# A change to a kernel

A Trainium2 kernel in raw Bass. Each change is traced through the code before it is run; then its result is given, and at the end why.

## The inputs

From the reference program:

~~~python
D_MODEL = 1024
BATCH = 1
SEQ = 512
DEPTH = 1
CTX_LEN = 256
GRID_W = 64
EPS = 1e-6
DN_HEADS = 8
DN_DK = 128
DN_DV = 128
DN_QK = DN_HEADS * DN_DK
DN_V = DN_HEADS * DN_DV
DN_CONV = 3
DN_CHUNK = 64
ATTN_HEADS = 8
ATTN_KV_HEADS = 2
ATTN_GROUP = ATTN_HEADS // ATTN_KV_HEADS
ATTN_DH = 128
ATTN_Q = ATTN_HEADS * ATTN_DH
ATTN_KV = ATTN_KV_HEADS * ATTN_DH
Q_BLOCK = 128
ROPE_THETA = 10000.0
ROPE_FREQS = ATTN_DH // 4
FFN_HIDDEN = 2816
FFN_RES_WEIGHT = 0.5
N_MOD = 9
IN_SIZES = (2 * DN_QK + DN_V, DN_V, 4 * DN_HEADS, ATTN_Q, 2 * ATTN_KV, 2 * D_MODEL)
IN_W = 2 * DN_QK + DN_V + DN_V + 4 * DN_HEADS + ATTN_Q + 2 * ATTN_KV + 2 * D_MODEL
kernel_name = 'hybrid_deltanet_gqa_macaron_prefix_block'
_drawn_inputs = setup_inputs
def setup_inputs(seed: int = 0) -> dict:
    key = jax.random.key(seed)
    ks = jax.random.split(key, 28)
    f32 = jnp.float32
    def nrm(i, shape, std):
        return std * jax.random.normal(ks[i], shape, f32)
    def gain(i, shape):
        return 1.0 + 0.1 * jax.random.normal(ks[i], shape, f32)
    dt = jnp.exp(jax.random.uniform(ks[15], (DEPTH, 2, DN_HEADS), f32, math.log(1e-3), math.log(1e-1)))
    return {
        'x': nrm(0, (BATCH, SEQ, D_MODEL), 1.0),
        'c': nrm(1, (BATCH, D_MODEL), 1.0),
        'ctx': nrm(2, (BATCH, CTX_LEN, D_MODEL), 1.0),
        'c_ctx': nrm(3, (D_MODEL,), 1.0),
        'w_mod': nrm(4, (DEPTH, D_MODEL, N_MOD * D_MODEL), 0.5 * D_MODEL ** -0.5),
        'b_mod': nrm(5, (DEPTH, N_MOD * D_MODEL), 0.01),
        'ffn1_pre': gain(6, (DEPTH, D_MODEL)),
        'ffn1_post': gain(7, (DEPTH, D_MODEL)),
        'ffn1_w_gu': nrm(8, (DEPTH, D_MODEL, 2 * FFN_HIDDEN), D_MODEL ** -0.5),
        'ffn1_w_down': nrm(9, (DEPTH, FFN_HIDDEN, D_MODEL), FFN_HIDDEN ** -0.5),
        'mix_pre': gain(10, (DEPTH, D_MODEL)),
        'mix_post': gain(11, (DEPTH, D_MODEL)),
        'w_in': nrm(12, (DEPTH, D_MODEL, IN_W), D_MODEL ** -0.5),
        'dn_conv': nrm(13, (DEPTH, DN_CONV, 2 * DN_QK + DN_V), DN_CONV ** -0.5),
        'dn_a_log': jnp.log(jax.random.uniform(ks[14], (DEPTH, 2, DN_HEADS), f32, 1.0, 16.0)),
        'dn_dt_bias': dt + jnp.log(-jnp.expm1(-dt)),
        'dn_out_norm': gain(16, (DEPTH, DN_DV)),
        'w_dn_out': nrm(17, (DEPTH, DN_V, D_MODEL), DN_V ** -0.5),
        'attn_q_norm': gain(18, (DEPTH, ATTN_DH)),
        'attn_k_norm': gain(19, (DEPTH, ATTN_DH)),
        'w_attn_out': nrm(20, (DEPTH, ATTN_Q, D_MODEL), ATTN_Q ** -0.5),
        'w_out': nrm(21, (DEPTH, D_MODEL, D_MODEL), D_MODEL ** -0.5),
        'ffn2_pre': gain(22, (DEPTH, D_MODEL)),
        'ffn2_post': gain(23, (DEPTH, D_MODEL)),
        'ffn2_w_gu': nrm(24, (DEPTH, D_MODEL, 2 * FFN_HIDDEN), D_MODEL ** -0.5),
        'ffn2_w_down': nrm(25, (DEPTH, FFN_HIDDEN, D_MODEL), FFN_HIDDEN ** -0.5),
    }
def setup_inputs(seed=0):
    import zlib
    import numpy as np
    out = dict(_drawn_inputs(seed))
    spreads = {}
    factors = {'b_mod': 3.823,
     'ffn1_post': 3.426,
     'attn_q_norm': 8.0,
     'attn_k_norm': 8.0,
     'ffn2_pre': 2.87,
     'ffn2_post': 3.91,
     'dn_out_norm': 3.493}
    for name, (base, spread) in spreads.items():
        noise = np.random.default_rng([zlib.crc32(name.encode()), seed]).standard_normal(out[name].shape)
        drawn = base * np.exp(spread * noise) if base else spread * noise
        out[name] = jnp.asarray(drawn.astype(out[name].dtype))
    for name, factor in factors.items():
        out[name] = (out[name] * factor).astype(out[name].dtype)
    return out
~~~

## The kernel

This version passes the check below. Parts that the changes do not touch are left out, as marked.

~~~python
import numpy as np
import concourse.bass as bass
from concourse import mybir
from concourse.alu_op_type import AluOpType as ALU
from contextlib import ExitStack
ACT = mybir.ActivationFunctionType
AX = mybir.AxisListType
F32 = mybir.dt.float32
F32R = mybir.dt.float32r
P = 128
D = 1024
KT = D // P
CTX, SEQ = 256, 512
T = CTX + SEQ
NC_CTX, NC_X = CTX // P, SEQ // P
NCH = NC_CTX + NC_X
EPS = 1e-6
H = 8
HKV = 2
DH = 128
HID = 2816 // P
FCH = [8, 8, 6]
RING = 4
N_FFN = 2 * HID + 3 * KT
B_FFN1 = 0
B_KV = B_FFN1 + N_FFN
B_Q = B_KV + 5
B_DN = B_Q + H
B_MERGE = B_DN + 4 * H
B_OUT = B_MERGE + 4 * KT
B_FFN2 = B_OUT + KT
NBLK = B_FFN2 + N_FFN
N_MOD = 72
N_MOD0 = 16
DVE_MOD0 = [8, 9, 10, 11, 12, 13]
LEVELS = 7
V_PRE1, V_POST1, V_PREM, V_POSTM, V_PRE2, V_POST2 = range(0, 48, 8)
V_BMOD = 48
V_QN, V_KN, V_DN, V_ALOG, V_DT = range(V_BMOD + N_MOD, V_BMOD + N_MOD + 5)
V_C = V_DT + 1
NV = V_C + 2 * KT
G_CONV, G_BETA, G_GC, G_BEG, G_KD, G_DCY = 0, 9, 21, 33, 45, 57
NG = 69
class Blk:
    def __init__(self, base, it, j):
        at = base + j
        self.n = at + it * 4
        self.raw = at % RING
        self.pair = at % 2
        self.turn = at // 2 + it * 2
        self.load = at // RING + it
        self.base, self.it, self.j = base, it, j
    def ahead(self, d):
        return Blk(self.base, self.it, self.j + d)
def build(nc, W, WMOD, XT, VEC, CONV, CA, CB, OUT, XS, stop=None, dbg=None):
    ctx = ExitStack()
    with ctx:
        base0 = 16512
        def at(name, kb, shape, dt=F32):
            return nc.alloc_sbuf_tensor_at(name, [P] + shape, dt, offset=base0 + int(kb * 1024))
        def sem(name):
            return ctx.enter_context(nc.semaphore(name))
# ... lines 63 to 65 left out
        h_hi = at("h_hi", 32, [KT, T], F32R)
        h_lo = at("h_lo", 56, [KT, T], F32R)
# ... lines 68 to 76 left out
        ident, ones, tri_ge, tri_le, swap = (ca[:, i, :] for i in range(5))
# ... lines 78 to 80 left out
        X = at("X", 100, [KT, T])
        g_hi = at("g_hi", 124, [8, T], F32R)
        g_lo = at("g_lo", 148, [8, T], F32R)
        Y = at("Y", 172, [KT, T])
# ... lines 85 to 109 left out
        q_raw, q_sq, q_rs, q_n = ([b0[:, 0:SEQ], at(f"q_{n}1", 171 + 2 * i, [SEQ])[:]]
                                  for i, (n, b0) in enumerate((("raw", a_raw), ("sq", a_sq), ("rs", a_rs), ("n", a_n))))
# ... lines 112 to 147 left out
        ps = ctx.enter_context(nc.psum_tensor("ps", [P, 8, 512], F32))
        S = {}
        def s(name):
            if name not in S:
                S[name] = sem(name)
            return S[name]
# ... lines 154 to 156 left out
        SQ = {0: 0, 2: 1, 3: 2, 4: 3}
        segs_all = [(0, CTX, 0), (CTX, T, 1)]
        segs_x = [(CTX, T, 1)]
        def bank(blk, seg):
            b = 2 * blk.pair + seg
            return ps[:, b, 0:(CTX, SEQ)[seg]]
        def half(x, lv, odd):
            n = 1 << lv
            return x.rearrange("p c (b e n) -> p c b e n", e=2, n=n)[:, :, :, odd, :]
        def halves(x, lv):
            return x.rearrange("p (c b n) -> p c b n", c=3, n=1 << lv)
        def loop(eng, iters, body, peel=False):
            if iters - peel > 0:
                with eng.Fori(0, iters - peel, 1) as it:
                    body(it)
            if peel:
                body(iters - 1)
        def all_read(eng, blocks):
            for p_ in range(2):
                eng.wait_ge(psum_read[p_], (blocks + 1 - p_) // 2 + 1)
        def ffn_parts(b0):
            b, hid = b0, 0
            for c, n in enumerate(FCH):
                yield "up", b, 2 * n, c, hid
                b += 2 * n
                yield "down", b, KT, c, hid
                b += KT
                hid += n
# ... lines 185 to 202 left out
            def load(n, slot):
                sp.wait_ge(s("w_split"), n - RING + 1)
                sp.dma_start(raw[:, slot], Wv[bass.ds(n, 1)].rearrange("b p k n -> p (b k) n"))\
                  .then_inc(w_loaded[slot], 16)
# ... lines 207 to 222 left out
        def _(g):
# ... lines 224 to 233 left out
            with g.Fori(0, (N_MOD - N_MOD0) // 2 - 1, 1) as it:
                for u in range(2):
                    g.wait_ge(s("mod_part"), it * 2 + (u + 2))
                    g.dma_start(w_mod[:, u], Mv[bass.ds(it * 2 + (N_MOD0 + 2 + u), 1)].rearrange("b p k n -> p (b k) n"))\
                     .then_inc(wmod_loaded[u], 16)
            g.wait_ge(s("mod_part"), N_MOD - N_MOD0 + 1)
            g.wait_ge(s("ss_ready"), 2)
            g.dma_start(cb[:], CB).then_inc(s("cb_loaded"), 16)
            if stop == "ffn1":
                return
            g.wait_ge(s("h_ready"), 2 * KT)
            g.dma_start(XS, X[:, :, CTX:T]).then_inc(s("x_spilled"), 16)
            g.wait_ge(s("x_spilled"), 16)
            def q_copies(it):
                g.wait_ge(s("o_at"), it * 4 + 1)
                for j in range(4):
                    g.wait_ge(s("at_rot"), it * 4 + (j + 3))
                    if j >= 2:
                        g.wait_ge(s("at_s"), it * 16 + 4 * (j - 1))
                    g.tensor_copy(a_q[:, j % 2, :], o_at[:, bass.ds(it * 4 + j, 1), :].rearrange("p a n -> p (a n)"))\
                     .then_inc(s("at_qc"), 1)
# ... lines 255 to 260 left out
            def bc(x):
                return x.unsqueeze(2).to_broadcast([P, x.shape[1], P])
# ... lines 263 to 265 left out
                def level(lv):
                    g.tensor_tensor(d_s[lv % 2][:, 1], d_l[:, 1], masks[:, 1, lv, :].unsqueeze(1).to_broadcast([P, NCH, P]),
                                    ALU.mult).then_inc(s("lvl1"), 1)
# ... lines 269 to 306 left out
        def _(a):
            zero, one, eps, eps_q = (small[:, i:i + 1] for i in range(4))
            def split(b):
                a.wait_ge(w_loaded[b.raw], (b.load + 1) * 16)
                a.activation(w_hi[:, b.pair], raw[:, b.raw], ACT.Copy).then_inc(s("w_hi"), 1)
            def step(b):
                a.wait_ge(s("gemm_done"), b.n + 1)
                if not (isinstance(b.n, int) and b.n + 2 >= NBLK):
                    split(b.ahead(2))
            def read_out(b, dst, seg_list, func=ACT.Copy):
                for lo, hi, sg_ in seg_list:
                    last = a.activation(dst(lo, hi), bank(b, sg_), func)
                last.then_inc(psum_read[b.pair], 1)
            def squares(r, src, lo, ready=None):
                q = SQ[r]
                for k in range(KT):
                    if q or k >= 2:
                        a.wait_ge(s("sq_used"), KT * q + k - 1)
                    if ready is not None:
                        a.wait_ge(s("x_new"), ready + k + 1)
                    a.activation(n_sq[:, k % 2, lo:T], src(k), ACT.Square).then_inc(s("sq_ready"), 1)
            def rstd(r, lo):
                if r in (2, 4):
                    a.wait_ge(s("sq_used"), KT * (SQ[r] + 1))
                else:
                    a.wait_ge(s("ss_ready"), (r + 1) // 2 + 1)
                segs = segs_all if lo == 0 else segs_x
                for l, h_, sg_ in segs:
                    last = a.activation(n_rs[:, l:h_], ps[:, 4 + sg_, 0:h_ - l], ACT.Ln, bias=eps, scale=1.0 / D)
                last.then_inc(s("ln_ready"), 1)
                a.wait_ge(s("ln_ready"), r + 1)
                a.activation(n_rs[:, lo:T], n_rs[:, lo:T], ACT.Exp, scale=-0.5).then_inc(s("rstd"), 1)
            def pre_norm(r, p, lo):
# ... lines 340 to 343 left out
                for k in range(KT):
                    a.wait_ge(s("nrm_ready"), KT * p + k + 1)
                    if k >= 2:
                        a.wait_ge(s("h_ready"), KT * p + k - 1)
                    for l, h_, sg_ in (segs_all if lo == 0 else segs_x):
                        last = a.activation(n_t2[:, k % 2, l:h_], n_t[:, k % 2, l:h_], ACT.Identity,
                                            bias=mod[:, 8 * mi + k, sg_:sg_ + 1], scale=drv[:, 2 * p, k, sg_:sg_ + 1])
                    last.then_inc(s("h_full"), 1)
                    a.wait_ge(s("h_full"), KT * p + k + 1)
                    a.activation(h_hi[:, k, lo:T], n_t2[:, k % 2, lo:T], ACT.Copy).then_inc(s("h_rounded"), 1)
            def ffn(i, b0, seg_list, peel_last):
                lo = seg_list[0][0]
                for kind, b, n, c, hid in ffn_parts(b0):
                    lastpart = peel_last and kind == "down" and c == 2
                    def up(it):
                        for j in range(4):
                            blk = Blk(b, it, j)
                            step(blk)
                            if j % 2 == 0:
                                read_out(blk, lambda l, h_: sg[:, l:h_], seg_list, ACT.Silu)
                            else:
                                a.wait_ge(psum_read[blk.pair], blk.turn + 2)
                                p_ = it * 2 + j // 2
                                a.activation(g_hi[:, bass.ds(p_, 1), lo:T].rearrange("p a n -> p (a n)"), gt[:, lo:T],
                                             ACT.Copy).then_inc(s("g_rounded"), 1)
                    def down(it):
                        for j in range(4):
                            blk = Blk(b, it, j)
                            step(blk)
                            if c == 0:
                                read_out(blk, lambda l, h_: Y[:, bass.ds(it * 4 + j, 1), l:h_].rearrange("p a n -> p (a n)"),
                                         seg_list)
                            if c == len(FCH) - 1:
                                a.wait_ge(psum_read[blk.pair], blk.turn + 2)
                                a.wait_ge(s("ysq_used"), it * 4 + (9 * i + j + 1))
                                a.activation((sg, gt)[j % 2][:, lo:T], Y[:, bass.ds(it * 4 + j, 1), lo:T].rearrange("p a n -> p (a n)"),
                                             ACT.Square).then_inc(s("ysq"), 1)
                    loop(a, n // 4, up if kind == "up" else down, lastpart)
# ... lines 382 to 395 left out
            def item_norm(n, width):
                a.activation(a_sq[:, 0:width], a_raw[:, 0:width], ACT.Square).then_inc(s("at_sq"), 1)
                a.wait_ge(s("at_ss"), n + 1)
                if width == T:
                    a.activation(a_rs[:, 0:CTX], ps[:, 4, 0:CTX], ACT.Ln, bias=eps, scale=1.0 / DH)
                    a.activation(a_rs[:, CTX:T], ps[:, 5, 0:SEQ], ACT.Ln, bias=eps, scale=1.0 / DH).then_inc(s("at_ln"), 1)
                else:
                    a.activation(a_rs[:, 0:SEQ], ps[:, 4, 0:SEQ], ACT.Ln, bias=eps, scale=1.0 / DH).then_inc(s("at_ln"), 1)
                a.wait_ge(s("at_ln"), n + 1)
                a.activation(a_rs[:, 0:width], a_rs[:, 0:width], ACT.Exp, scale=-0.5).then_inc(s("at_rs"), 1)
            for j in range(2):
                blk = Blk(B_KV, 0, j)
                step(blk)
                if j:
                    a.wait_ge(s("at_nrm"), j)
                read_out(blk, lambda l, h_: a_raw[:, l:h_], segs_all)
                a.wait_ge(psum_read[blk.pair], blk.turn + 2)
                item_norm(j, T)
            for j in range(2, 4):
                blk = Blk(B_KV, 0, j)
                step(blk)
                a.wait_ge(s("at_nrm"), 2)
                if j == 3:
                    a.wait_ge(s("at_vt"), 1)
# ... lines 420 to 433 left out
            a.wait_ge(s("ba_gc"), 1)
            a.activation(bgt[:, 1, :], bgt[:, 0, :], ACT.Exp).then_inc(s("ba_x"), 1)
            a.wait_ge(s("ba_gt"), 1)
            for d in range(2):
                a.activation(gall[:, :, G_DCY + 6 * d:G_DCY + 6 * d + 6],
                             ps[:, 6, 96:192].rearrange("p (c e h) -> p e h c", c=NCH, e=2)[:, d], ACT.Exp)\
                 .then_inc(s("ba_x"), 1)
            a.activation(bgt[:, 2, :], bgt[:, 2, :], ACT.Exp).then_inc(s("ba_x"), 1)
            a.wait_ge(s("x_spilled"), 16)
            def q_rstd(n, sl):
                a.wait_ge(s("at_ss"), n + 3)
                a.activation(q_rs[sl], ps[:, 4 + sl, 0:SEQ], ACT.Ln, bias=eps, scale=1.0 / DH).then_inc(s("at_ln"), 1)
                a.wait_ge(s("at_ln"), n + 3)
                a.activation(q_rs[sl], q_rs[sl], ACT.Exp, scale=-0.5).then_inc(s("at_rs"), 1)
            def queries(it):
                for j in range(4):
                    n = it * 4 + j
                    blk = Blk(B_Q, it, j)
                    step(blk)
                    a.wait_ge(s("at_nrm"), n + 1)
                    a.activation(q_raw[j % 2], bank(blk, 1), ACT.Copy).then_inc(psum_read[blk.pair], 1)
                    a.wait_ge(psum_read[blk.pair], blk.turn + 2)
                    a.activation(q_sq[j % 2], q_raw[j % 2], ACT.Square).then_inc(s("at_sq"), 1)
                    if j:
                        q_rstd(it * 4 + (j - 1), (j - 1) % 2)
                q_rstd(it * 4 + 3, 1)
            loop(a, 2, queries)
            a.wait_ge(s("gall"), 1)
            a.wait_ge(s("at_rot"), H + 2)
            def heads(it):
                a.wait_ge(s("o_at"), it * 4 + 1)
                a.activation(a_vc[:], a_v[:, :, bass.ds(it, 1), :].rearrange("p c a n -> p (c a) n"),
                             ACT.Copy).then_inc(s("at_vcur"), 1)
                def evac_pt(i):
                    a.wait_ge(s("at_tr"), it * 16 + (i + 1))
                    t = i % 4
                    a.activation(a_pt[i // 4 % 2][:, :, P * t:P * t + P].rearrange("p (b c) n -> p b c n", b=2),
                                 ps[:, 0:2, 0:384].rearrange("p b (c n) -> p b c n", c=3), ACT.Copy)\
                     .then_inc(s("at_pt"), 1)
                def out_head(j):
                    n = it * 4 + j
                    a.wait_ge(s("at_pv"), n + 1)
                    a.activation(o_at[:, bass.ds(n, 1), :].rearrange("p a n -> p (a n)"), ps[:, 2 + j % 2, 0:SEQ], ACT.Copy)\
                     .then_inc(s("o_at"), 1)
                for i in range(16):
                    t = i % 4
                    a.wait_ge(s("at_max"), it * 16 + (i + 1))
                    a.activation(a_p[:, i % 2, :].rearrange("p (b n) -> p b n", b=2),
                                 ps[:, 4 + 2 * (i % 2):6 + 2 * (i % 2), 0:384],
                                 ACT.Exp, bias=a_m[:, 1, t:t + 1], scale=DH ** -0.5,
                                 accum_out=a_m[:, 2, t:t + 1]).then_inc(s("at_p"), 1)
                    if i:
                        evac_pt(i - 1)
                    if i >= 4 and t == 2:
                        out_head(i // 4 - 1)
                evac_pt(15)
                out_head(3)
# ... lines 491 to 493 left out
            def take(b):
                a.wait_ge(s("gemm_done"), b.n + 1)
                if b.j:
                    a.wait_ge(s("conv"), b.it * 3 + b.j)
                    a.activation(d_up[:, 1:CTX + 1], bank(b, 0), ACT.Copy)
                a.activation(d_up[:, CTX + 3:T + 3], bank(b, 1), ACT.Copy).then_inc(psum_read[b.pair], 1)
                split(b.ahead(2))
# ... lines 501 to 567 left out
            def merge(it):
                for j in range(4):
                    blk = Blk(B_MERGE, it, j)
                    step(blk)
                    dst = (m_a[:], m_s[:, 0, :], m_b[:], m_s[:, 1, :])[j]
                    if j < 2:
                        a.wait_ge(s("merged"), it + 1)
                    if j == 2:
                        a.wait_ge(s("gated"), it * 2 + 1)
                    read_out(blk, lambda l, h_: dst, segs_x, ACT.Sigmoid if j % 2 else ACT.Copy)
                a.wait_ge(s("merged"), it + 2)
                a.activation(m_hi[:, bass.ds(it, 1), :].rearrange("p a n -> p (a n)"), m_b[:], ACT.Copy).then_inc(s("m_rounded"), 1)
            loop(a, KT, merge)
            def out_proj(it):
                for j in range(4):
                    blk = Blk(B_OUT, it, j)
                    step(blk)
                    read_out(blk, lambda l, h_: Y[:, bass.ds(it * 4 + j, 1), l:h_].rearrange("p a n -> p (a n)"), segs_x)
# ... lines 586 to 595 left out
        def _(v):
            def split(b):
                v.wait_ge(s("w_hi"), b.n + 1)
                v.tensor_tensor(w_lo[:, b.pair], raw[:, b.raw], w_hi[:, b.pair].bitcast(F32), ALU.subtract)\
                 .then_inc(s("w_split"), 1)
            def step(b):
                if not (isinstance(b.n, int) and b.n + 2 >= NBLK):
                    split(b.ahead(2))
            def mod_part(done, load, slot):
                v.wait_ge(wmod_loaded[slot], (load + 1) * 16)
                v.wait_ge(s("mod_fold"), done + 1)
                for k in range(KT):
                    for c in range(2):
                        acc = m_part[:, slot, c, :]
                        if k == 0:
                            x = v.tensor_scalar(acc, w_mod[:, slot, k, :], silc[:, k, c:c + 1], None, ALU.mult)
                        else:
                            v.wait_ge(s("mod_acc"), done * 14 + (2 * k + c - 1))
                            x = v.scalar_tensor_tensor(acc, w_mod[:, slot, k, :], silc[:, k, c:c + 1], acc, ALU.mult, ALU.add)
                        if k < KT - 1:
                            x.then_inc(s("mod_acc"), 1)
                x.then_inc(s("mod_part"), 1)
            def mod_sums(u0, u1, bank_):
                bias = vec[:, V_BMOD + u0:V_BMOD + u1].unsqueeze(2).to_broadcast([P, u1 - u0, 2])
                v.tensor_tensor(mod[:, u0:u1, :], ps[:, bank_, 2 * u0:2 * u1].rearrange("p (u c) -> p u c", c=2), bias, ALU.add)\
                 .then_inc(s("mod_out"), 1)
            def derive(i, mi, vcol, add, mul):
                gain = vec[:, vcol:vcol + KT].unsqueeze(2).to_broadcast([P, KT, 2])
                return v.scalar_tensor_tensor(drv[:, i], mod[:, 8 * mi:8 * mi + 8, :], add if add else mul, gain,
                                              ALU.add if add else ALU.mult, ALU.mult)
            def sum_squares(r, lo):
                r = SQ[r]
                for k in range(KT):
                    v.wait_ge(s("sq_ready"), KT * r + k + 1)
                    if k == 0:
                        if r:
                            v.wait_ge(s("sq_used"), KT * r)
                        v.tensor_copy(n_acc[:, lo:T], n_sq[:, 0, lo:T]).then_inc(s("sq_used"), 1)
                    else:
                        v.wait_ge(s("sq_used"), KT * r + k)
                        v.tensor_tensor(n_acc[:, lo:T], n_acc[:, lo:T], n_sq[:, k % 2, lo:T], ALU.add).then_inc(s("sq_used"), 1)
            def pre_norm(r, p, lo):
                v.wait_ge(s("rstd"), r + 1)
                def low(k):
                    v.wait_ge(s("h_rounded"), KT * p + k + 1)
                    v.tensor_tensor(h_lo[:, k, lo:T], n_t2[:, k % 2, lo:T], h_hi[:, k, lo:T].bitcast(F32), ALU.subtract)\
                     .then_inc(s("h_ready"), 1)
                for k in range(KT):
                    if k >= 2:
# ... lines 645 to 649 left out
            def post_norm(r, p, lo):
                v.wait_ge(s("rstd"), r + 1)
                v.wait_ge(s("h_ready"), KT * (p + 1))
                for k in range(KT):
                    if k >= 2:
                        v.wait_ge(s("x_new"), KT * p + k - 1)
                    v.tensor_tensor(n_t[:, k % 2, lo:T], Y[:, k, lo:T], n_rs[:, lo:T], ALU.mult).then_inc(s("yn"), 1)
                    v.wait_ge(s("yn"), KT * p + k + 1)
                    for l, h_, sg_ in (segs_all if lo == 0 else segs_x):
                        last = v.scalar_tensor_tensor(X[:, k, l:h_], n_t[:, k % 2, l:h_], drv[:, 2 * p + 1, k, sg_:sg_ + 1],
                                                      X[:, k, l:h_], ALU.mult, ALU.add)
                    last.then_inc(s("x_new"), 1)
                v.wait_ge(s("x_new"), KT * (p + 1))
            def ffn(i, b0, seg_list, peel_last, mod_from=None):
                lo = seg_list[0][0]
                u0 = mod_from
                pairs = i * HID
                ys = 2 * KT * i
                for kind, b, n, c, hid in ffn_parts(b0):
                    lastpart = peel_last and kind == "down" and c == 2
                    def up(it, b=b, hid=hid, u0=u0):
                        for j in range(4):
                            blk = Blk(b, it, j)
                            if j % 2 == 0:
                                step(blk)
                            else:
                                v.wait_ge(s("gemm_done"), blk.n + 1)
                                v.wait_ge(psum_read[1 - blk.pair], blk.ahead(-1).turn + 2)
                                v.wait_ge(s("g_ready"), it * 2 + (pairs + hid + j // 2 + 1))
                                for l, h_, sg_ in seg_list:
                                    last = v.tensor_tensor(gt[:, l:h_], sg[:, l:h_], bank(blk, sg_), ALU.mult)
                                last.then_inc(psum_read[blk.pair], 1)
                                step(blk)
                                p_ = it * 2 + j // 2
                                v.wait_ge(s("g_rounded"), it * 2 + (pairs + hid + j // 2 + 1))
                                v.tensor_tensor(g_lo[:, bass.ds(p_, 1), lo:T].rearrange("p a n -> p (a n)"), gt[:, lo:T],
                                                g_hi[:, bass.ds(p_, 1), lo:T].rearrange("p a n -> p (a n)").bitcast(F32),
                                                ALU.subtract).then_inc(s("g_ready"), 1)
                            if u0 is not None:
                                mod_part(it * 4 + (u0 + j), it * 2 + (u0 // 2 + j // 2), j % 2)
                    def down(it, b=b, c=c, u0=u0):
                        for j in range(4):
                            blk = Blk(b, it, j)
                            step(blk)
                            if c:
                                v.wait_ge(s("gemm_done"), blk.n + 1)
                                yk = Y[:, bass.ds(it * 4 + j, 1), :].rearrange("p a n -> p (a n)")
                                for l, h_, sg_ in seg_list:
                                    last = v.tensor_tensor(yk[:, l:h_], yk[:, l:h_], bank(blk, sg_), ALU.add)
                                last.then_inc(psum_read[blk.pair], 1)
                            if u0 is not None and j % 2:
                                mod_part(it * 2 + (u0 + j // 2), it + u0 // 2, j // 2)
                            if c == len(FCH) - 1:
                                v.wait_ge(s("ysq"), it * 4 + (KT * i + j + 1))
                                v.wait_ge(s("ysq_used"), it * 4 + (9 * i + j + 2))
                                v.tensor_tensor(y_acc[:, lo:T], y_acc[:, lo:T], (sg, gt)[j % 2][:, lo:T], ALU.add)\
                                 .then_inc(s("ysq_used"), 1)
                    if kind == "down" and c == len(FCH) - 1:
                        v.memset(y_acc[:], 0.0).then_inc(s("ysq_used"), 1)
                    if kind == "down" and c:
                        all_read(v, b - 2 * FCH[c])
                    loop(v, n // 4, up if kind == "up" else down, lastpart)
                    if u0 is not None:
                        u0 += n if kind == "up" else n // 2
                all_read(v, b0 + N_FFN)
            zero, one, eps, eps_q = (small[:, i:i + 1] for i in range(4))
            v.memset(zero, 0.0)
            v.memset(one, 1.0)
            v.memset(eps, EPS)
            v.memset(eps_q, EPS * DH).then_inc(s("small_set"), 1)
            v.memset(m_part[:, 1], 0.0).then_inc(s("mod_part"), 1)
            sum_squares(0, 0)
            v.wait_ge(s("silc"), 1)
            for i, u in enumerate(DVE_MOD0):
                v.wait_ge(s(f"mod0_loaded{u // 4}"), 16)
                for k in range(KT):
                    for c in range(2):
                        acc, w = m0_part[:, i, c, :], w_mod0[u // 4][:, u % 4, P * k:P * k + P]
                        if k == 0:
                            x = v.tensor_scalar(acc, w, silc[:, k, c:c + 1], None, ALU.mult)
                        else:
                            v.wait_ge(s("mod0_acc"), 14 * i + 2 * k + c - 1)
                            x = v.scalar_tensor_tensor(acc, w, silc[:, k, c:c + 1], acc, ALU.mult, ALU.add)
                        if k < KT - 1:
                            x.then_inc(s("mod0_acc"), 1)
                x.then_inc(s("mod0_part"), 1)
            v.wait_ge(s("tables_loaded"), 16)
            v.wait_ge(s("mod_mm"), N_MOD0)
            mod_sums(0, N_MOD0, 7)
            v.wait_ge(s("mod_out"), 1)
            derive(0, 1, V_PRE1, 1.0, None).then_inc(s("drv"), 1)
            split(Blk(0, 0, 0))
            split(Blk(0, 0, 1))
            v.wait_ge(s("drv"), 1)
            pre_norm(0, 0, 0)
            ffn(0, B_FFN1, segs_all, False, 0)
            v.wait_ge(s("mod_fold"), N_MOD - N_MOD0 + 2)
            mod_sums(N_MOD0, N_MOD, 6)
# ... lines 748 to 758 left out
            def item(n, width, gain, dst_x, dst_c=None, bufs=(a_raw, a_rs, a_n), bk=6):
                v.wait_ge(s("at_rs"), n + 1)
                if dst_c is not None:
                    v.scalar_tensor_tensor(dst_c, bufs[0][:, 0:CTX], gain, bufs[1][:, 0:CTX], ALU.mult, ALU.mult)
                o = width - SEQ
                v.scalar_tensor_tensor(bufs[2][:, 0:SEQ], bufs[0][:, o:width], gain, bufs[1][:, o:width], ALU.mult, ALU.mult)\
                 .then_inc(s("at_nrm"), 1)
                v.wait_ge(s("at_nrm"), n + 1)
                if not (isinstance(n, int) and n == 0):
                    v.wait_ge(s("at_rot"), n)
                v.tensor_tensor(a_t1[:], bufs[2][:, 0:SEQ], rope_c, ALU.mult)
                v.wait_ge(s("at_swap"), n + 1)
                v.tensor_tensor(a_t2[:], ps[:, bk, :], rope_s, ALU.mult).then_inc(s("at_t2"), 1)
                v.wait_ge(s("at_t2"), n + 1)
                v.tensor_tensor(dst_x, a_t1[:], a_t2[:], ALU.add).then_inc(s("at_rot"), 1)
            v.wait_ge(s("cb_loaded"), 16)
            for j in range(2):
# ... lines 776 to 800 left out
            def hc_of(t, d):
                return t[:, 48 * d:48 * d + 48].rearrange("p (c h) -> p h c", c=NCH)
# ... lines 803 to 811 left out
            last.then_inc(s("ba_gt"), 1)
            v.wait_ge(s("ba_x"), 1)
            v.wait_ge(s("ba_gc"), 2)
            for d in range(2):
                last = v.tensor_tensor(gall[:, :, G_BEG + 6 * d:G_BEG + 6 * d + 6],
                                       gall[:, :, G_BETA + 6 * d:G_BETA + 6 * d + 6], hc_of(bgt[:, 1], d), ALU.mult)
            v.wait_ge(s("ba_x"), 4)
            for d in range(2):
                last = v.tensor_copy(gall[:, :, G_KD + 6 * d:G_KD + 6 * d + 6], hc_of(bgt[:, 2], d))
            last.then_inc(s("gall"), 1)
            v.wait_ge(s("x_spilled"), 16)
            def queries(it):
                def query(j):
                    n = it * 4 + j
                    item(n + 2, SEQ, vec[:, V_QN:V_QN + 1], o_at[:, bass.ds(n, 1), :].rearrange("p a n -> p (a n)"),
                         bufs=(q_raw[j % 2], q_rs[j % 2], q_n[j % 2]), bk=6 + j % 2)
                for j in range(4):
                    step(Blk(B_Q, it, j))
                    if j:
                        query(j - 1)
                query(3)
            loop(v, 2, queries)
            def heads(it):
                def normalise(i):
                    t = i % 4
                    v.wait_ge(s("at_p"), it * 16 + (i + 1))
                    v.reciprocal(a_m[:, 2, t:t + 1], a_m[:, 2, t:t + 1]).then_inc(s("at_rc"), 1)
                    v.wait_ge(s("at_rc"), it * 16 + (i + 1))
                    v.tensor_scalar(a_p[:, i % 2, :], a_p[:, i % 2, :], a_m[:, 2, t:t + 1], None, ALU.mult)\
                     .then_inc(s("at_pn"), 1)
                for i in range(16):
                    t = i % 4
                    v.wait_ge(s("at_s"), it * 16 + (i + 1))
                    v.tensor_reduce(out=a_m[:, 0, t:t + 1], in_=ps[:, 4 + 2 * (i % 2):6 + 2 * (i % 2), 0:384],
                                    op=ALU.max, axis=AX.XY).then_inc(s("at_mx"), 1)
                    v.wait_ge(s("at_mx"), it * 16 + (i + 1))
                    v.tensor_scalar(a_m[:, 1, t:t + 1], a_m[:, 0, t:t + 1], -DH ** -0.5, None, ALU.mult)\
                     .then_inc(s("at_max"), 1)
                    if i:
                        normalise(i - 1)
                normalise(15)
# ... lines 853 to 855 left out
            def bc(x):
                return x.unsqueeze(2).to_broadcast([P, x.shape[1], P])
            v.wait_ge(s("gall"), 1)
            v.wait_ge(s("d_up0"), 1)
            def tables(h):
                v.tensor_copy(hc[:], gall[:, bass.ds(h, 1), :].rearrange("p a n -> p (a n)")).then_inc(s("hc"), 1)
            def dn_head(h, final):
                b = [Blk(B_DN, h, j) for j in range(4)]
                def conv(j):
                    v.wait_ge(psum_read[b[j].pair], b[j].turn + 2)
                    lo = CTX + 2 if j == 0 else 0
                    n = T + 2 - lo
                    c = d_c[:, j, lo:]
                    tap = [hc[:, 3 * j + i:3 * j + i + 1] for i in range(3)]
                    v.tensor_scalar(c, d_up[:, lo:lo + n], tap[0], None, ALU.mult).then_inc(s("tap"), 1)
                    v.wait_ge(s("tap"), h * 6 + 2 * j + 1)
                    v.scalar_tensor_tensor(c, d_up[:, lo + 1:lo + 1 + n], tap[1], c, ALU.mult, ALU.add).then_inc(s("tap"), 1)
                    v.wait_ge(s("tap"), h * 6 + 2 * j + 2)
                    v.scalar_tensor_tensor(c, d_up[:, lo + 2:lo + 2 + n], tap[2], c, ALU.mult, ALU.add).then_inc(s("conv"), 1)
                    step(b[j])
# ... lines 876 to 895 left out
                def level(lv):
                    v.tensor_tensor(d_s[lv % 2][:, 0], d_l[:, 0], masks[:, 0, lv, :].unsqueeze(1).to_broadcast([P, NCH, P]),
                                    ALU.mult).then_inc(s("lvl0"), 1)
# ... lines 899 to 997 left out
            def out_proj(it):
                for j in range(4):
                    step(Blk(B_OUT, it, j))
# ... lines 1001 to 1008 left out
        def _(pe):
            def mm(out, lhsT, rhs, start=True, stop=True):
                return pe.matmul(out, lhsT, rhs, start=start, stop=stop)
            def gemm(b, hi, lo, seg_list, kt=KT, off=0, ready=None):
                pe.wait_ge(s("w_split"), b.n + 1)
                pe.wait_ge(psum_read[b.pair], b.turn + 1)
                for k in range(kt):
                    if ready is not None:
                        pe.wait_ge(ready[0], ready[1] + k + 1)
                    for i, (w, x) in enumerate(((w_hi, hi), (w_hi, lo), (w_lo, hi))):
                        for l, h_, sg_ in seg_list:
                            last = mm(bank(b, sg_), w[:, b.pair, k, :], x[:, k, l - off:h_ - off],
                                      k == 0 and i == 0, k == kt - 1 and i == 2)
                last.then_inc(s("gemm_done"), 1)
            def mod_fold(done, slot):
                pe.wait_ge(s("mod_part"), done + 1)
                for c in range(2):
                    col = 2 * (N_MOD0 - 1) + c
                    at_ = slice(2 * done + col, 2 * done + col + 1) if isinstance(done, int) else bass.ds(done * 2 + col, 1)
                    last = mm(ps[:, 6, at_], m_part[:, slot, c, :], ones[:, 0:1])
                last.then_inc(s("mod_fold"), 1)
            def sum_squares(r, lo):
                r = SQ[r]
                for k in range(KT):
                    pe.wait_ge(s("sq_ready"), KT * r + k + 1)
                    for l, h_, sg_ in (segs_all if lo == 0 else segs_x):
                        last = mm(ps[:, 4 + sg_, 0:h_ - l], ones, n_sq[:, k % 2, l:h_], k == 0, k == KT - 1)
                    last.then_inc(s("sq_used"), 1)
            def sum_partitions(r, lo):
                if r in SQ:
                    acc = n_acc
                    pe.wait_ge(s("sq_used"), KT * (SQ[r] + 1))
                else:
                    acc = y_acc
                    pe.wait_ge(s("ysq_used"), 10 if r == 1 else 19)
                for l, h_, sg_ in (segs_all if lo == 0 else segs_x):
                    last = mm(ps[:, 4 + sg_, 0:h_ - l], ones, acc[:, l:h_])
                last.then_inc(s("ss_ready"), 1)
            def ffn(i, b0, seg_list, mod_from=None):
                u0 = mod_from
                pairs = i * HID
                for kind, b, n, c, hid in ffn_parts(b0):
                    if kind == "up":
                        def body(it, b=b, u0=u0, c=c):
                            for j in range(4):
                                gemm(Blk(b, it, j), h_hi, h_lo, seg_list, ready=(s("h_ready"), 2 * KT * i) if j == 0 and c == 0 else None)
                                if u0 is not None:
                                    mod_fold(it * 4 + (u0 + j), 1 - j % 2)
                    else:
                        def body(it, b=b, u0=u0, c=c, hid=hid):
                            for j in range(4):
                                gemm(Blk(b, it, j), g_hi, g_lo, seg_list, FCH[c],
                                     ready=(s("g_ready"), pairs + hid + 1) if j == 0 else None)
                                if u0 is not None and j % 2:
                                    mod_fold(it * 2 + (u0 + j // 2), 1 - j // 2)
                    loop(pe, n // 4, body)
                    if u0 is not None:
                        u0 += n if kind == "up" else n // 2
            pe.wait_ge(s("silc"), 1)
            for u in range(N_MOD0):
                if u in DVE_MOD0:
                    continue
                pe.wait_ge(s(f"mod0_loaded{u // 4}"), 16)
                for k in range(KT):
                    last = mm(ps[:, 7, 2 * u:2 * u + 2], w_mod0[u // 4][:, u % 4, P * k:P * k + P], silc[:, k, :],
                              k == 0, k == KT - 1)
                last.then_inc(s("mod_mm"), 1)
            pe.wait_ge(s("ca_loaded"), 16)
            sum_partitions(0, 0)
            for i, u in enumerate(DVE_MOD0):
                pe.wait_ge(s("mod0_part"), i + 1)
                for c in range(2):
                    last = mm(ps[:, 7, 2 * u + c:2 * u + c + 1], m0_part[:, i, c, :], ones[:, 0:1])
                last.then_inc(s("mod_mm"), 1)
            ffn(0, B_FFN1, segs_all, 0)
            mod_fold(N_MOD - N_MOD0, 1)
            sum_partitions(1, 0)
            if stop == "ffn1":
                return
            sum_squares(2, 0)
            for j in range(2):
                gemm(Blk(B_KV, 0, j), h_hi, h_lo, segs_all, ready=(s("h_ready"), KT))
                pe.wait_ge(s("at_sq"), j + 1)
                mm(ps[:, 4, 0:CTX], ones, a_sq[:, 0:CTX])
                mm(ps[:, 5, 0:SEQ], ones, a_sq[:, CTX:T]).then_inc(s("at_ss"), 1)
                if j:
                    pe.wait_ge(s("at_rot"), j)
                pe.wait_ge(s("at_nrm"), j + 1)
                mm(ps[:, 6, :], swap, a_n[:, 0:SEQ]).then_inc(s("at_swap"), 1)
            pe.wait_ge(s("at_rot"), 2)
            for j in range(2, 4):
                blk = Blk(B_KV, 0, j)
                gemm(blk, h_hi, h_lo, segs_all)
                pe.wait_ge(psum_read[blk.pair], blk.turn + 2)
                if j == 3:
                    pe.wait_ge(s("at_vc"), 1)
                for c in range(NCH):
                    last = pe.transpose(ps[:, 6 + c // 3, P * (c % 3):P * (c % 3) + P], a_raw[:, P * c:P * c + P], ident)
                last.then_inc(s("at_vt"), 1)
            gemm(Blk(B_KV, 0, 4), h_hi, h_lo, segs_all)
            pe.wait_ge(s("ba_bx"), 2)
            pe.wait_ge(s("at_vc"), 2)
            for c in range(NCH):
                last = pe.transpose(ps[:, 6 + c // 3, P * (c % 3):P * (c % 3) + P], bx[:, P * c:P * c + P], ident)
            last.then_inc(s("ba_tr"), 1)
            pe.wait_ge(s("ba_bg"), 1)
            mm(ps[:, 6, 0:48], tri_le, bg[:, :, 32:40])
            mm(ps[:, 6, 48:96], tri_ge, bg[:, :, 40:48])
            mm(ps[:, 6, 96:192], ones, bg[:, :, 32:48]).then_inc(s("ba_sum"), 1)
            pe.wait_ge(s("ba_x"), 3)
            def queries(it):
                def q_sum(j):
                    n = it * 4 + j
                    pe.wait_ge(s("at_sq"), n + 3)
                    mm(ps[:, 4 + j % 2, :], ones, q_sq[j % 2]).then_inc(s("at_ss"), 1)
                def q_swap(j):
                    n = it * 4 + j
                    pe.wait_ge(s("at_nrm"), n + 3)
                    mm(ps[:, 6 + j % 2, :], swap, q_n[j % 2]).then_inc(s("at_swap"), 1)
                for j in range(4):
                    gemm(Blk(B_Q, it, j), h_hi, h_lo, segs_x)
                    if j >= 1:
                        q_sum(j - 1)
                    if j >= 2:
                        q_swap(j - 2)
                q_swap(2)
                q_sum(3)
                q_swap(3)
            loop(pe, 2, queries)
            pe.wait_ge(s("at_rot"), H + 2)
            def heads(it):
                pe.wait_ge(s("o_at"), it * 4 + 1)
                def scores(i):
                    j, t = i // 4, i % 4
                    if t == 0:
                        pe.wait_ge(s("at_qc"), it * 4 + (j + 1))
                    if i >= 2:
                        pe.wait_ge(s("at_p"), it * 16 + (i - 1))
                    for k in range(2):
                        last = mm(ps[:, 4 + 2 * (i % 2) + k, 0:384], a_q[:, j % 2, P * t:P * t + P],
                                  a_kt[:, bass.ds(it, 1), 384 * k:384 * k + 384].rearrange("p a n -> p (a n)"))
                    last.then_inc(s("at_s"), 1)
                scores(0)
                scores(1)
                for i in range(16):
                    j, t = i // 4, i % 4
                    pe.wait_ge(s("at_pn"), it * 16 + (i + 1))
                    if i:
                        pe.wait_ge(s("at_pt"), it * 16 + i)
                    for c in range(NCH):
                        last = pe.transpose(ps[:, c // 3, P * (c % 3):P * (c % 3) + P],
                                            a_p[:, i % 2, P * c:P * c + P], ident)
                    last.then_inc(s("at_tr"), 1)
                    if i < 14:
                        scores(i + 2)
                    if t == 3:
                        pe.wait_ge(s("at_pt"), it * 16 + (i + 1))
                        if j == 0:
                            pe.wait_ge(s("at_vcur"), it + 1)
                        if j >= 2:
                            pe.wait_ge(s("o_at"), it * 4 + j)
                        for c in range(NCH):
                            last = mm(ps[:, 2 + j % 2, :], a_vc[:, c], a_pt[j % 2][:, c], c == 0, c == NCH - 1)
                        last.then_inc(s("at_pv"), 1)
            loop(pe, 2, heads)
            if stop == "at":
                return
            pe.wait_ge(s("o_at"), H + 1)
            def dn_gemm(h, j):
                gemm(Blk(B_DN, h, j), h_hi, h_lo, segs_x if j in (0, 3, 4) else segs_all)
            def dn_head(h, final):
                b = [Blk(B_DN, h, j) for j in range(4)]
# ... lines 1181 to 1191 left out
                mm(ps[:, 5, 0:CTX], ones, d_sq[:, SEQ:SEQ + CTX])
                mm(ps[:, 6, :], ones, d_sq[:, SEQ + CTX:]).then_inc(s("d_ss"), 1)
                dn_gemm(h, 3)
                off = [c * P + (2 if c >= NC_CTX else 0) for c in range(NCH)]
                def tokens(i):
                    for c in range(NCH):
                        last = pe.transpose(ps[:, 2 - 2 * i + c // 3, P * (c % 3):P * (c % 3) + P],
                                             d_c[:, 1 + i, off[c]:off[c] + P], ident)
                    last.then_inc(s("d_tok"), 1)
# ... lines 1201 to 1276 left out
                pe.wait_ge(s("od_sq"), h + 1)
                mm(ps[:, 2, :], ones, d_sq[:, 0:SEQ]).then_inc(s("od_ss"), 1)
            dn_gemm(0, 0)
            with pe.Fori(0, H - 1, 1) as h:
# ... lines 1281 to 1284 left out
            def merge(it):
                for j in range(4):
                    hi, lo, off = ((odn_hi, odn_lo, CTX), (h_hi, h_lo, 0), (oat_hi, oat_lo, CTX), (h_hi, h_lo, 0))[j]
                    gemm(Blk(B_MERGE, it, j), hi, lo, segs_x, off=off, ready=(s("o_split"), H * j // 2) if j % 2 == 0 else None)
            loop(pe, KT, merge)
            pe.wait_ge(s("m_ready"), KT)
            def out_proj(it):
                for j in range(4):
                    gemm(Blk(B_OUT, it, j), m_hi, m_lo, segs_x, off=CTX)
# ... lines 1294 to 1298 left out
ORDER = [list(range(NCH)), list(range(NC_CTX))[::-1] + list(range(NC_CTX, NCH))[::-1]]
def _constants():
    i = np.arange(P)
    eye = np.eye(P, dtype=np.float32)
    swap = np.zeros((P, P), np.float32)
# ... lines 1304 to 1314 left out
    pos = np.stack([np.repeat(np.arange(SEQ // 64), 64), np.tile(np.arange(64), SEQ // 64)]).astype(np.float32)
# ... lines 1316 to 1322 left out
def _tiles(w):
    K, N = w.shape
    t = w.reshape(K // P, P, N // P, P).transpose(2, 1, 0, 3)
    if K < D:
        t = np.concatenate([t, np.zeros((N // P, P, KT - K // P, P), w.dtype)], 2)
    return t.reshape(N // P, P, D)
def _ffn_blocks(w_gu, w_down):
    gu = _tiles(w_gu)
    out, hid = [], 0
    for n in FCH:
        pair = np.stack([gu[hid:hid + n], gu[HID + hid:HID + hid + n]], 1)
        out += [pair.reshape(2 * n, P, D), _tiles(w_down[hid * P:(hid + n) * P])]
        hid += n
    return out
def layout(i):
# ... lines 1338 to 1346 left out
    W = np.concatenate(_ffn_blocks(i["ffn1_w_gu"][0], i["ffn1_w_down"][0])
# ... lines 1348 to 1359 left out
    return dict(W=W, WMOD=_tiles(i["w_mod"][0]), XT=np.concatenate([i["ctx"][0], i["x"][0]]).T,
                VEC=vec, CONV=conv, CA=ca, CB=cb)
def kernel(**inputs):
    import concourse.bacc as bacc
    from concourse.bass_utils import run_bass_kernel_spmd as run
    arrays = {k: np.ascontiguousarray(a) for k, a in layout({k: np.asarray(a) for k, a in inputs.items()}).items()}
    nc = bacc.Bacc("TRN2", target_bir_lowering=False, num_devices=1)
    args = [nc.dram_tensor(k, a.shape, F32, kind="ExternalInput").ap() for k, a in arrays.items()]
    out = nc.dram_tensor("out", [D, SEQ], F32, kind="ExternalOutput").ap()
    spill = nc.dram_tensor("x_spill", [P, KT, SEQ], F32, kind="Internal").ap()
    build(nc, *args, out, spill)
    r = run(nc, [arrays], core_ids=[0])
    return np.ascontiguousarray(r.results[0]["out"].T).reshape(1, SEQ, D)
~~~

## The check

Each version is built for the chip and then run in the instruction-level simulator with its race detector on. The run must end, and the outputs must be finite and agree with the reference within bounds. A version can fail by a data race, a semaphore race, a deadlock, NaN or inf, wrong values, a read of memory that it has not written, or a refusal by the build. The simulator fills memory that was never written with NaN and refuses most reads of bytes that still belong to an earlier tile. The race detector takes semaphore waits and drains, with what follows from them, as order. Queue order serves between TensorE's matmuls and transposes, except in the row-tile case below; on another engine it does not order a compute instruction's write after an earlier compute instruction's read, whatever the distance. It also counts as data races, when nothing orders them, two engines on one PSUM bank and 32-partition quadrant, reads included; two matmuls from different row tiles of one tiling mode into one bank and quadrant; and two Pool instructions in which different Q7 cores both read or both write the same 16 partitions, the cores being counted from each operand's start partition. A wait on an engine's compute instruction covers its earlier compute instructions. Most reads of SBUF or PSUM bytes last written under another tensor's name are refused, padding included.

## Change 1, to the kernel above

~~~diff
--- before.py
+++ after.py
@@ -697,13 +697,15 @@
                                 for l, h_, sg_ in seg_list:
                                     last = v.tensor_tensor(yk[:, l:h_], yk[:, l:h_], bank(blk, sg_), ALU.add)
                                 last.then_inc(psum_read[blk.pair], 1)
-                            if u0 is not None and j % 2:
+                            if u0 is not None and j == 1:
                                 mod_part(it * 2 + (u0 + j // 2), it + u0 // 2, j // 2)
                             if c == len(FCH) - 1:
                                 v.wait_ge(s("ysq"), it * 4 + (KT * i + j + 1))
                                 v.wait_ge(s("ysq_used"), it * 4 + (9 * i + j + 2))
                                 v.tensor_tensor(y_acc[:, lo:T], y_acc[:, lo:T], (sg, gt)[j % 2][:, lo:T], ALU.add)\
                                  .then_inc(s("ysq_used"), 1)
+                            if u0 is not None and j == 3:
+                                mod_part(it * 2 + (u0 + j // 2), it + u0 // 2, j // 2)
                     if kind == "down" and c == len(FCH) - 1:
                         v.memset(y_acc[:], 0.0).then_inc(s("ysq_used"), 1)
                     if kind == "down" and c:
@@ -1081,60 +1083,66 @@
                     last = mm(ps[:, 7, 2 * u + c:2 * u + c + 1], m0_part[:, i, c, :], ones[:, 0:1])
                 last.then_inc(s("mod_mm"), 1)
             ffn(0, B_FFN1, segs_all, 0)
+            sum_partitions(1, 0)
             mod_fold(N_MOD - N_MOD0, 1)
-            sum_partitions(1, 0)
             if stop == "ffn1":
                 return
             sum_squares(2, 0)
-            for j in range(2):
-                gemm(Blk(B_KV, 0, j), h_hi, h_lo, segs_all, ready=(s("h_ready"), KT))
+            def k_sum(j):
                 pe.wait_ge(s("at_sq"), j + 1)
                 mm(ps[:, 4, 0:CTX], ones, a_sq[:, 0:CTX])
                 mm(ps[:, 5, 0:SEQ], ones, a_sq[:, CTX:T]).then_inc(s("at_ss"), 1)
+            def k_swap(j):
                 if j:
                     pe.wait_ge(s("at_rot"), j)
                 pe.wait_ge(s("at_nrm"), j + 1)
                 mm(ps[:, 6, :], swap, a_n[:, 0:SEQ]).then_inc(s("at_swap"), 1)
-            pe.wait_ge(s("at_rot"), 2)
-            for j in range(2, 4):
-                blk = Blk(B_KV, 0, j)
-                gemm(blk, h_hi, h_lo, segs_all)
+            def v_tokens(j):
+                blk = Blk(B_KV, 0, 2 + j)
                 pe.wait_ge(psum_read[blk.pair], blk.turn + 2)
-                if j == 3:
+                if j:
                     pe.wait_ge(s("at_vc"), 1)
                 for c in range(NCH):
                     last = pe.transpose(ps[:, 6 + c // 3, P * (c % 3):P * (c % 3) + P], a_raw[:, P * c:P * c + P], ident)
                 last.then_inc(s("at_vt"), 1)
+            gemm(Blk(B_KV, 0, 0), h_hi, h_lo, segs_all, ready=(s("h_ready"), KT))
+            gemm(Blk(B_KV, 0, 1), h_hi, h_lo, segs_all)
+            k_sum(0)
+            gemm(Blk(B_KV, 0, 2), h_hi, h_lo, segs_all)
+            k_swap(0)
+            k_sum(1)
+            gemm(Blk(B_KV, 0, 3), h_hi, h_lo, segs_all)
+            k_swap(1)
+            pe.wait_ge(s("at_rot"), 2)
+            v_tokens(0)
             gemm(Blk(B_KV, 0, 4), h_hi, h_lo, segs_all)
+            v_tokens(1)
+            gemm(Blk(B_Q, 0, 0), h_hi, h_lo, segs_x)
             pe.wait_ge(s("ba_bx"), 2)
             pe.wait_ge(s("at_vc"), 2)
             for c in range(NCH):
                 last = pe.transpose(ps[:, 6 + c // 3, P * (c % 3):P * (c % 3) + P], bx[:, P * c:P * c + P], ident)
             last.then_inc(s("ba_tr"), 1)
+            gemm(Blk(B_Q, 0, 1), h_hi, h_lo, segs_x)
             pe.wait_ge(s("ba_bg"), 1)
             mm(ps[:, 6, 0:48], tri_le, bg[:, :, 32:40])
             mm(ps[:, 6, 48:96], tri_ge, bg[:, :, 40:48])
             mm(ps[:, 6, 96:192], ones, bg[:, :, 32:48]).then_inc(s("ba_sum"), 1)
-            pe.wait_ge(s("ba_x"), 3)
-            def queries(it):
-                def q_sum(j):
-                    n = it * 4 + j
-                    pe.wait_ge(s("at_sq"), n + 3)
-                    mm(ps[:, 4 + j % 2, :], ones, q_sq[j % 2]).then_inc(s("at_ss"), 1)
-                def q_swap(j):
-                    n = it * 4 + j
-                    pe.wait_ge(s("at_nrm"), n + 3)
-                    mm(ps[:, 6 + j % 2, :], swap, q_n[j % 2]).then_inc(s("at_swap"), 1)
-                for j in range(4):
-                    gemm(Blk(B_Q, it, j), h_hi, h_lo, segs_x)
-                    if j >= 1:
-                        q_sum(j - 1)
-                    if j >= 2:
-                        q_swap(j - 2)
-                q_swap(2)
-                q_sum(3)
-                q_swap(3)
-            loop(pe, 2, queries)
+            def q_sum(n):
+                pe.wait_ge(s("at_sq"), n + 3)
+                mm(ps[:, 4 + n % 2, :], ones, q_sq[n % 2]).then_inc(s("at_ss"), 1)
+            def q_swap(n):
+                if n == 0:
+                    pe.wait_ge(s("ba_x"), 3)
+                pe.wait_ge(s("at_nrm"), n + 3)
+                mm(ps[:, 6 + n % 2, :], swap, q_n[n % 2]).then_inc(s("at_swap"), 1)
+            for n in range(H):
+                if n + 2 < H:
+                    gemm(Blk(B_Q, 0, n + 2), h_hi, h_lo, segs_x)
+                q_sum(n)
+                if n:
+                    q_swap(n - 1)
+            q_swap(H - 1)
             pe.wait_ge(s("at_rot"), H + 2)
             def heads(it):
                 pe.wait_ge(s("o_at"), it * 4 + 1)
~~~

### Trace

1. Hunks in order.
 - Vector `ffn.down`: `mod_part` for `j == 3` moves below the `y_acc` add. It touches `m_part`, `w_mod`, `mod_part` and `mod_fold`.
 - PE after `ffn(0, ...)`: `sum_partitions(1, 0)` (banks 4, 5, `y_acc`, `ss_ready`) now precedes the last `mod_fold` (bank 6, `m_part`).
 - PE K/V part: helpers `k_sum`, `k_swap`, `v_tokens`; the gemms of blocks 68 to 72 are interleaved with them. Banks 0–3 serve the gemms and 4–7 the rest.
 - PE gates: query gemm 0 is raised ahead of the `ba_*` steps and query gemm 1 between them.
 - PE queries: the two-trip loop becomes one straight line over `n in range(H)`, with gemm `n + 2` issued first, then `q_sum(n)`, then `q_swap(n - 1)`. The `ba_x` wait moves into `q_swap(0)`. The ACT and Vector query loops are unchanged.

2. Moved `mod_part`. Could it form a cycle? In trip `it` of a down part, Vector's `j == 3` part waits for the PE fold issued after gemm `j == 1`, and that fold needs an earlier part only. PE's fold at `j == 3` reads slot 0, filled at `j == 1`. The `ysq` that Vector now waits for first comes from ACT after its `step`, which needs `gemm_done` and loaded weights, not this `mod_part`. No cycle.

3. `sum_partitions(1, 0)` first. It waits `ysq_used` >= 10: one memset and, after the earlier count, the eight adds. It writes banks 4 and 5, while the fold writes bank 6. Vector's `mod_sums(N_MOD0, N_MOD, 6)` still waits on `mod_fold`, so bank 6 is covered. On Pool, `g.wait_ge(s("ss_ready"), 2)` before `g.dma_start(cb[:], CB)` used to imply that the last fold had read `m_part`; now it does not. Whether `cb` shares bytes with `m_part` depends on address lines left out, so this stays an unproved race.

4. K part. `B_KV` = 2*22 + 24 = 68. Block 70 (gemm 2) needs `w_split` >= 71, which is Vector's `step` of block 68. In the new order it precedes `k_swap(0)`, so Vector must run that step before `item(0)` waits for `at_swap`. Those Vector lines are left out. On the printed lines, `k_sum(0)` gives `at_ss` 1, ACT gives `at_rs` 1, and Vector gives `at_nrm` 1, which frees `k_swap(0)` and ACT's read of block 69. Then `at_sq` 2 frees `k_sum(1)`; ACT's earlier Ln reads of banks 4 and 5 precede that increment on its own queue. `k_swap(1)` waits `at_rot` >= 1, which covers Vector's read of bank 6.

5. V part and gates. `v_tokens(0)` waits `psum_read[0]` >= 37, ACT's read of block 70. Gemm 72 needs that same read. `v_tokens(1)` waits `psum_read[1]` >= 37 and `at_vc` >= 1, which `at_vt` 1 feeds. Block 73 uses pair 1 and needs psum count 37, already met. Block 74 uses pair 0 and needs 38, ACT's read of block 72. `gemm_done` for block 72 no longer implies that the transposes of `v_tokens(1)` are finished; ACT's block 72 lines and the address of `bx` are left out, so nothing is concluded there.

6. Query start. `B_Q` = 73. At n = 0, gemm Q2 (block 75) needs `w_split` >= 76, given by Vector's `step(Blk(B_Q, 0, 0))`, issued before any query item. `q_sum(0)` waits `at_sq` >= 3. At n = 1, gemm Q3 (block 76) needs Vector's step of Q1, which is issued before `query(0)`. `q_sum(1)` follows, then `q_swap(0)` with `at_nrm` >= 3. The moved `ba_x` wait is harmless for banks 4 and 5, since `at_sq` 3 comes after the `ba_x` increments on ACT.

7. Middle of the first Vector trip. At n = 2, gemm Q4 (block 77) needs the split of 77, made by Vector's step of Q2 (block 75). Vector runs that after `query(0)`, which waits `at_swap` >= 3; `q_swap(0)` gave it at n = 1. At n = 3, gemm Q5 (block 78) needs Vector's step of Q3 (block 76), after `query(1)`. That waits `at_swap` >= 4, given by `q_swap(1)` at n = 2. PE then issues `q_sum(3)` and `q_swap(2)`, making `at_swap` 5.

8. Boundary between Vector's trips. Is the same rhythm kept at n = 4? PE issues `gemm(Blk(B_Q, 0, 6), ...)`, block 79, which waits `pe.wait_ge(s("w_split"), b.n + 1)`, that is 80. The split of block 79 is made by Vector's step of Q4 (block 77), through `split(b.ahead(2))`. Q4 is `step(Blk(B_Q, it, j))` at `it = 1, j = 0`. Before that, trip 0 ends with `query(2)` after the step of Q3 and then the trailing `query(3)`.

9. `query(3)` calls `item(5, ...)`, which holds `v.wait_ge(s("at_swap"), n + 1)`, that is 6. The count is two from `k_swap`, then `q_swap(0)` = 3, `q_swap(1)` = 4, `q_swap(2)` = 5 and `q_swap(3)` = 6. In the new PE order `q_swap(3)` runs at n = 4, after gemm Q6 and `q_sum(4)`. So PE waits at gemm Q6 for `w_split` 80, and Vector waits in `query(3)` for `at_swap` 6, which only a later PE instruction gives.

10. Can either side be released elsewhere? `w_split` is incremented by Vector's `split`, once per block. After the step of Q3, blocks 0 to 78 are split, a count of 79. ACT can run its step of Q4 and even write `w_hi` for block 79, but the subtract sits on Vector behind the blocked wait. The Trainium skill's TensorE page says that LDWEIGHTS can be pulled ahead while MATMULs stay in program order, so the queued swap matmul cannot pass gemm Q6. The removed loop ended each trip with `q_swap(2)`, `q_sum(3)`, `q_swap(3)` before the next trip's gemms, which kept this wait satisfiable. The cycle holds on every schedule.

11. Remaining places. At n = 6 and 7 no gemm is issued; the tail `q_swap(H - 1)` would serve the second trip's `query(3)`. Bank reuse among `q_sum` and `q_swap` is guarded by `at_sq` and `at_nrm`.

12. Weighing. The certain fault is the cycle between PE at block 79 and Vector at `item(5)`. The possible faults met earlier (`cb` against `m_part`, `bx` against the late transposes) rest on left-out addresses and stay unproved. The forecast is a deadlock in the query phase, with PE waiting for `w_split` 80 and Vector for `at_swap` 6.

Verdict before the run: it deadlocks (chance of passing: 3 in 100).

### Result

The version deadlocked.

~~~text
DeadlockException: Deadlock detected!
simulate(): machine quiescent with 9 timeline(s) still parked — deadlock:
  Core 0: PE waits for DVE, DVE waits for PE.
  The program has branches, so an instruction said to be still to come may never run.
  Core 0: PE is stuck at I-7974 (EventSemaphore, just before kernel.py:1013): w_split (Sem116) is 79 and must be >= 80. DVE I-4273 (TensorTensor, kernel.py:599) adds 1 on each pass of its loop, and DVE is stuck in that loop at I-4349; 45 more instructions would add to it.
  Core 0: DVE is stuck at I-4349 (TensorTensor, kernel.py:773): at_swap (Sem209) is 5 and must be >= 6. PE I-8002 (Matmult, kernel.py:1013) would add 1, but comes 26 instructions after I-7974, where PE is stuck; 4 more instructions would add to it.
  Core 0: ACT is stuck at I-1069 (Activation, kernel.py:445): at_ss (Sem162) is 6 and must be >= 7. PE I-8000 (Matmult, kernel.py:1013) would add 1, but comes 25 instructions after I-7974, where PE is stuck; 3 more instructions would add to it.
  Core 0: SP is stuck at I-10767 (FusedRegOps, just before kernel.py:205): w_split (Sem116) is 79 and must be >= 80. DVE I-4273 (TensorTensor, kernel.py:599) adds 1 on each pass of its loop, and DVE is stuck in that loop at I-4349; 45 more instructions would add to it.
  Core 0: PL is s
~~~

## Trying a fix

Steps 8 to 10 found it: PE is stuck with `w_split` 79 of 80, before gemm Q6 (block 79), and DVE in `item(5)` with `at_swap` 5 of 6. ACT's `at_ss` 6 of 7 only follows. `q_swap(3)` must precede that gemm.

~~~diff
--- before.py
+++ after.py
@@ -1138,8 +1138,10 @@
                 mm(ps[:, 6 + n % 2, :], swap, q_n[n % 2]).then_inc(s("at_swap"), 1)
             for n in range(H):
+                if n == H // 2:
+                    q_swap(n - 1)
                 if n + 2 < H:
                     gemm(Blk(B_Q, 0, n + 2), h_hi, h_lo, segs_x)
                 q_sum(n)
-                if n:
+                if n and n != H // 2:
                     q_swap(n - 1)
             q_swap(H - 1)
~~~

`q_sum(3)` at n = 3 lets ACT and DVE raise `at_nrm` to 6, so the early `q_swap(3)` can run. It completes `item(5)`, and the step of Q4 brings `w_split` to 80. The second trip ends with no gemm ahead of `q_swap(7)`. Swap counts and bank guards stay the same. The deadlock may still hide a race that rests on left-out addresses, such as `cb` against `m_part`; that is the main remaining risk. Chance of passing: 80 in 100.

The patched version passed the check.

The patched version passed, so the cycle is gone and no second fault showed; it was not run on a chip. The patch cures the fault: `q_swap(3)` needs only `at_nrm` 6, which follows from `q_swap(2)` and `q_sum(3)`, both issued at n = 3. PE now waits for `at_nrm` 6 before gemm Q6; the change had put that wait after gemm Q6 and `q_sum(4)`, where the unchanged Vector loop could not be served. Another place to mend is Vector's `queries`, by carrying the trailing `query(3)` past the next trip's first step; that was not tried.

## Why change 1 failed

The deciding rule is in the code: each queue runs in its own order, and a wait can be met only by an increment that does not stand behind that wait, on its own queue or through another. The removed PE loop met Vector's `query(3)` at the end of each trip, before any gemm of the next, which protected the Vector loop. A chip would hang too, as the semaphore waits are unsatisfiable; not run there.

The trace in hindsight. The forecast was right, and steps 8 to 10 decided it and hold. Step 2 leans on an unprinted `mod_fold` increment without saying so: PE's printed folds number 57, while Vector waits for `N_MOD - N_MOD0 + 2`, that is 58. Step 3 leans on an unprinted `ysq_used` increment ("after the earlier count"), and its `cb` doubt on unprinted addresses. Step 4 and the `bx` doubt of step 5 also rest on left-out lines. The patched version keeps both doubtful orders: the last fold after `sum_partitions(1, 0)`, and the transposes of `v_tokens(1)` after gemm 72. It passed, so the check found no race in either; it was not run on a chip.

To carry over. When a two-trip loop on one engine is flattened into a skewed pipeline while its partner keeps the loop, trace the trip boundary: the partner's tail may wait for something the new order issues only after work that needs the partner's next trip.
